# A change to a kernel

A Trainium2 kernel in raw Bass. Each change is traced through the code before it is run; then its result is given, and at the end why.

## The inputs

From the reference program:

~~~python
D_MODEL = 1024
BATCH = 1
SEQ = 128
DEPTH = 1
DEC_BATCH = 1
DEC_SEQ = 512
PAST_LEN = 128
GRID_W = 64
HEAD_DIM = 64
A_HEADS = 8
A_KV_HEADS = 2
A_WINDOW = 128
A_BLOCK = 128
B_HEADS = 8
NA_ROWS = 8
NA_COLS = 16
D_FF = -(-8 * D_MODEL // (3 * 256)) * 256
ROPE_BASE = 10000.0
RMS_EPS = 1e-6
NEG = -1e30
A_Q = A_HEADS * HEAD_DIM
A_KV = A_KV_HEADS * HEAD_DIM
B_W = B_HEADS * HEAD_DIM
D_IN = A_Q + 2 * A_KV + 3 * B_W + 2 * D_MODEL
SPLITS = [A_Q, A_Q + A_KV, A_Q + 2 * A_KV, A_Q + 2 * A_KV + B_W,
          A_Q + 2 * A_KV + 2 * B_W, A_Q + 2 * A_KV + 3 * B_W,
          A_Q + 2 * A_KV + 3 * B_W + D_MODEL]
kernel_name = "hybrid_dit_window_natten_prefix_step"
_drawn_inputs = setup_inputs
def setup_inputs(seed: int = 0) -> dict:
    key = jax.random.key(seed)
    ks = jax.random.split(key, 26)
    f32 = jnp.float32
    nrm = lambda k, s: jax.random.normal(k, s, dtype=f32)
    return {
        "x_prompt": nrm(ks[0], (BATCH, SEQ, D_MODEL)),
        "x_sample": nrm(ks[1], (DEC_BATCH, DEC_SEQ, D_MODEL)),
        "cache_a_k": nrm(ks[2], (DEC_BATCH, DEPTH, PAST_LEN, A_KV_HEADS, HEAD_DIM)),
        "cache_a_v": nrm(ks[3], (DEC_BATCH, DEPTH, PAST_LEN, A_KV_HEADS, HEAD_DIM)),
        "cache_b_k": nrm(ks[4], (DEC_BATCH, DEPTH, PAST_LEN, B_HEADS, HEAD_DIM)),
        "cache_b_v": nrm(ks[5], (DEC_BATCH, DEPTH, PAST_LEN, B_HEADS, HEAD_DIM)),
        "c": nrm(ks[6], (DEC_BATCH, D_MODEL)),
        "c_ctx": nrm(ks[7], (D_MODEL,)),
        "w_ada": nrm(ks[8], (DEPTH, D_MODEL, 6 * D_MODEL)) * (0.5 * D_MODEL ** -0.5),
        "b_ada": nrm(ks[9], (DEPTH, 6 * D_MODEL)) * 0.02,
        "g_attn": 1.0 + 0.05 * nrm(ks[10], (DEPTH, D_MODEL)),
        "w_in": nrm(ks[11], (DEPTH, D_MODEL, D_IN)) * D_MODEL ** -0.5,
        "q_norm_a": 1.0 + 0.05 * nrm(ks[12], (DEPTH, HEAD_DIM)),
        "k_norm_a": 1.0 + 0.05 * nrm(ks[13], (DEPTH, HEAD_DIM)),
        "q_norm_b": 1.0 + 0.05 * nrm(ks[14], (DEPTH, HEAD_DIM)),
        "k_norm_b": 1.0 + 0.05 * nrm(ks[15], (DEPTH, HEAD_DIM)),
        "sink_a": nrm(ks[16], (DEPTH, A_HEADS)),
        "rpb_b": 0.1 * nrm(ks[17], (DEPTH, B_HEADS, 2 * NA_ROWS - 1, 2 * NA_COLS - 1)),
        "w_out_a": nrm(ks[18], (DEPTH, A_Q, D_MODEL)) * A_Q ** -0.5,
        "w_out_b": nrm(ks[19], (DEPTH, B_W, D_MODEL)) * B_W ** -0.5,
        "w_o": nrm(ks[20], (DEPTH, D_MODEL, D_MODEL)) * D_MODEL ** -0.5,
        "g_ffn": 1.0 + 0.05 * nrm(ks[21], (DEPTH, D_MODEL)),
        "w_gate": nrm(ks[22], (DEPTH, D_MODEL, D_FF)) * D_MODEL ** -0.5,
        "w_up": nrm(ks[23], (DEPTH, D_MODEL, D_FF)) * D_MODEL ** -0.5,
        "w_down": nrm(ks[24], (DEPTH, D_FF, D_MODEL)) * D_FF ** -0.5,
    }
def setup_inputs(seed=0):
    import zlib
    import numpy as np
    out = dict(_drawn_inputs(seed))
    spreads = {}
    factors = {'cache_a_k': 7.559,
     'cache_a_v': 6.153,
     'cache_b_k': 5.789,
     'cache_b_v': 4.335,
     'q_norm_a': 8.0,
     'q_norm_b': 8.0,
     'sink_a': 64.0,
     'rpb_b': 8.0,
     'g_ffn': 3.932}
    for name, (base, spread) in spreads.items():
        noise = np.random.default_rng([zlib.crc32(name.encode()), seed]).standard_normal(out[name].shape)
        drawn = base * np.exp(spread * noise) if base else spread * noise
        out[name] = __import__('jax').numpy.asarray(drawn.astype(out[name].dtype))
    for name, factor in factors.items():
        out[name] = (out[name] * factor).astype(out[name].dtype)
    return out
~~~

## The kernel

This version passes the check below. Parts that the changes do not touch are left out, as marked.

~~~python
import numpy as np
import concourse.bass as bass
from concourse import mybir
from contextlib import ExitStack, contextmanager
P = 128
D_MODEL, D_FF = 1024, 2816
CTX, LAT = 128, 512
T = CTX + LAT
TH = T // 2
KT = D_MODEL // P
GRID_W, HD = 64, 64
ROWS = LAT // GRID_W
# ... lines 13 to 15 left out
BIG = 3.0e38
# ... lines 17 to 20 left out
RING = 4
N_QKV = 18
U_GATE = N_QKV
N_GATE = 8
N_GATE_ATT = 7
U_OUT = U_GATE + N_GATE
U_MERGE = U_OUT + 4
U_WO = U_MERGE + 12
U_FFN = U_WO + KT
FF_PARTS = [8, 8, 6]
N_UNITS = U_FFN + sum(2 * f + KT for f in FF_PARTS)
SHIFT1, SCALE1, GATE1, SHIFT2, SCALE2, GATE2 = range(6)
# ... lines 33 to 36 left out
V_BADA, V_GATTN, V_GFFN, V_GAIN, V_SINK, N_VEC = 0, 48, 56, 64, 68, 76
C_IDENT, C_HEADS, C_ONE, C_COS, C_SIN, C_MASK, N_CONST = 0, 128, 130, 131, 643, 1155, 1667
QA, KA, QB, KB, VA_T, VB_T = 0, 4, 5, 9, 13, 14
N_STAT = 13
STAT_COLS = 10
class Chain:
    def __init__(self, eng, sem):
        self.eng, self.sem, self.n, self.loop = eng, sem, 0, 0
    def mark(self, ins):
        ins.then_inc(self.sem, 1)
        self.n += 1
    def wait(self):
        self.eng.wait_ge(self.sem, self.n + self.loop)
# ... lines 50 to 58 left out
def hybrid_dit_program(nc, x_t, c_t, c_row, w_scale1, w_ada, w_main, vecs, consts, cache_ka,
# ... lines 60 to 62 left out
    ds = bass.ds
    ctx = ExitStack()
    with ctx:
        def sb(name, shape, dt=F32, scope=ctx):
            return scope.enter_context(nc.sbuf_tensor(name, shape, dt))
        def sem(name):
            return ctx.enter_context(nc.semaphore(name))
        vec = sb("vec", [P, N_VEC])
        cst = sb("cst", [P, C_COS])
        mod = sb("mod", [P, 48 * 2])
# ... lines 73 to 78 stand in the diff
        csilu = sb("csilu", [P, 4 * KT * 2])
        stat_sd = sb("stat_sd", [P, N_STAT * STAT_COLS])
        stat_r = sb("stat_r", [P, N_STAT * STAT_COLS])
        x = sb("x", [P, KT * T])
        stage = sb("stage", [P, RING, 1024])
        w_hi = sb("w_hi", [P, RING, 1024], F32R)
        w_lo = sb("w_lo", [P, RING, 1024], F32R)
        h_hi = sb("h_hi", [P, KT, T], F32R)
        h_lo = sb("h_lo", [P, KT, T], F32R)
# ... lines 88 to 102 stand in the diff
        ta, tb = scr_tile(0), scr_tile(1)
        ft = [scr_tile(4), scr_tile(5)]
        fp = [scr_tile(6), scr_tile(7)]
        with ExitStack() as s1:
            qk = sb("qk", [P, N_STAT, T], scope=s1)
# ... lines 108 to 121 left out
            cbc, junk = bb_flat[:, 0:2048], bb_flat[:, 2048:3072]
            ada1_st = ([qk[:, :, :].rearrange("p a t -> p (a t)")[:, i * 1024:(i + 1) * 1024] for i in range(8)]
                       + [vf[:, :, :].rearrange("p a t -> p (a t)")[:, i * 1024:(i + 1) * 1024] for i in range(2)])
        with ExitStack() as s2:
            y_hi = sb("y_hi", [P, KT, T], F32R, scope=s2)
            y_lo = sb("y_lo", [P, KT, T], F32R, scope=s2)
            m_hi = sb("m_hi", [P, KT, T], F32R, scope=s2)
            m_lo = sb("m_lo", [P, KT, T], F32R, scope=s2)
        ps = ctx.enter_context(nc.psum_tensor("ps", [P, 8, 512], F32))
        ident, heads1, one1 = cst[:, C_IDENT:C_IDENT + P], cst[:, C_HEADS:C_HEADS + 2], cst[:, C_ONE:C_ONE + 1]
        BC = [KA] + list(range(QB, QB + 4)) + list(range(KB, KB + 4))
        def slot_ps(s):
            return ps[:, 2 * s:2 * s + 2, 0:TH]
# ... lines 135 to 141 stand in the diff
        bias_in = [sem(f"bias_in{i}") for i in range(4)]
        ada1_in = [sem(f"ada1_in{i}") for i in range(ADA1_SLOTS)]
        ada2_in = [sem(f"ada2_in{i}") for i in range(ADA2_SLOTS)]
        cbc_in = sem("cbc_in")
# ... lines 146 to 148 left out
        eps_set = sem("eps_set")
        c_tanh = sem("c_tanh")
        c_ready = sem("c_ready")
        ada_pe = sem("ada_pe")
        ada_dve = sem("ada_dve")
        mod1 = sem("mod1")
# ... lines 155 to 160 stand in the diff
        hi_done, lo_done, pe_unit = sem("hi_done"), sem("lo_done"), sem("pe_unit")
        act_read = sem("act_read")
        dve_read = sem("dve_read")
        qsq_done, ss_done, stat_sqrt, stat_ready = (sem(n) for n in ("qsq_done", "ss_done", "stat_sqrt", "stat_ready"))
# ... lines 165 to 171 left out
        cb_tanh, cbc_ready, m32_done, mhi_done, m_ready = (sem(n) for n in ("cb_tanh", "cbc_ready", "m32_done", "mhi_done", "m_ready"))
# ... lines 173 to 232 left out
        def load_x(eng, k):
            eng.dma_start(x[:, k * T:(k + 1) * T], x_t[:, k, :]).then_inc(x_in[k], 16)
        block = ctx.enter_context(nc.Block())
        @block.sync
        def _(sp):
            def load_unit(u, slot):
                sp.dma_start(stage[:, slot, :], w_main[u, :, :]).then_inc(stage_in[slot], 16)
            def load_pair(k):
                for m, src in enumerate((w_scale1[k, :, :], w_ada[k, :, :])):
                    slot = (2 * k + m) % ADA1_SLOTS
# ... lines 243 to 289 left out
            with sp.Fori(0, n4) as i:
                for j in range(RING):
                    u = U_WO + j
                    sp.wait_ge(lo_done, i * RING + (u - RING + 1))
                    sp.dma_start(stage[:, u % RING, :], w_main[ds(i * RING + u, 1), :, :].rearrange("a p n -> p (a n)")
                                 ).then_inc(stage_in[u % RING], 16)
            for u in range(U_WO + n4 * RING, N_UNITS):
                load_next(u)
            for n in range(KT):
                sp.wait_ge(y_done, n + 1)
                sp.dma_start(y_t[:, n, :], x[:, n * T:(n + 1) * T]).then_inc(out_y, 16)
            sp.wait_ge(out_kv, 64)
            sp.wait_ge(out_y, 16 * KT)
# ... lines 303 to 309 stand in the diff
                    pool.wait_ge(bc_done, i - 3)
                r = stat_r[:, tile * STAT_COLS:(tile + 1) * STAT_COLS].unsqueeze(2).to_broadcast([P, STAT_COLS, HD])
                nc.gpsimd.tensor_copy(r_wide[i % 4].rearrange("p (c d) -> p c d", d=HD), r).then_inc(wide_done, 1)
        @block.scalar
        def _(act):
            own = Chain(act, act_own)
            def split_hi(u, slot):
# ... lines 317 to 365 stand in the diff
                act.dma_start(dst, src).then_inc(cache_in, 16)
            split_hi(3, 3)
            for u in range(N_QKV):
                slot = u % 3 if u < VB_T else u % 2
# ... lines 370 to 378 stand in the diff
                    fn, kw, dst = ACT.Copy, {}, vf[:, u - VA_T, :]
                if u <= KA or u == VA_T:
                    act.activation(halves(dst), src[:, :, 0:TH], fn, **kw).then_inc(act_read, 1)
                else:
                    act.activation(dst[:, 0:CTX], src[:, 0, 0:CTX], fn, **kw)
                    r0 = (TH - CTX) // GRID_W
                    act.activation(grid_cols(dst)[:, 0:r0, :],
                                   src[:, 0, CTX:TH].rearrange("p (r c) -> p r c", c=GRID_W), fn, **kw)
                    act.activation(grid_cols(dst)[:, r0:ROWS, :],
                                   src[:, 1, 0:TH].rearrange("p (r c) -> p r c", c=GRID_W), fn, **kw).then_inc(act_read, 1)
                split_hi(u + RING, u % RING)
                if u == VA_T:
                    act.wait_ge(ss_done, N_STAT)
                    act.activation(stat_sd[:, :], ps[:, 7, 0:N_STAT * STAT_COLS], ACT.Sqrt, bias=eps,
                                   scale=1.0 / HD).then_inc(stat_sqrt, 1)
# ... lines 394 to 411 left out
            def exps(r):
# ... lines 413 to 417 left out
                ins = act.activation(e_sb[r % 2][:, lo:hi], s_neg[r % 2][:, lo:hi], ACT.Exp,
                                     bias=nmax[:, r % 4:r % 4 + 1], scale=-1.0, accum_out=rsum[:, r % 4:r % 4 + 1])
                if mixer == "A":
                    head = V_SINK + t + 4 * hh
                    ins = act.activation(esink[:, r % 4:r % 4 + 1], vec[:, head:head + 1], ACT.Exp,
                                         bias=nmax[:, r % 4:r % 4 + 1])
# ... lines 424 to 427 left out
            def copy_pt(r):
# ... lines 429 to 432 left out
                whole = sum(n == P for _, n, _ in parts) * P
# ... lines 434 to 457 left out
            for n in range(KT):
                if n < 4:
                    u, merged = U_OUT + n, gates[2 * n]
                else:
                    u, merged = U_MERGE + 3 * (n - 4), ta
                    for m, dst in ((0, ta), (1, tb)):
                        act.wait_ge(pe_unit, u + 1)
                        if n > 4:
                            act.wait_ge(m_ready, n)
                        act.activation(halves(dst), slot_ps(m), ACT.Tanh, scale=0.5).then_inc(act_read, 1)
                        split_hi(u + RING, u % RING)
                        u += 1
                act.wait_ge(pe_unit, u + 1)
# ... lines 471 to 485 stand in the diff
                    for j in range(2):
                        s = 2 * j
                        act.wait_ge(pe_unit, i * 4 + (u0 + 2 * j + 1))
                        act.activation(halves(ft[j]), slot_ps(s), ACT.Tanh, scale=0.5).then_inc(tanh_done, 1)
                        split_hi(i * 4 + (u0 + 2 * j + RING), (u0 + 2 * j) % RING)
                        act.wait_ge(pe_unit, i * 4 + (u0 + 2 * j + 2))
                        split_hi(i * 4 + (u0 + 2 * j + 1 + RING), (u0 + 2 * j + 1) % RING)
                        act.wait_ge(a32_done, i * 2 + (f0 + j + 1))
                        act.activation(y_hi[:, ds(i * 2 + j, 1), :].rearrange("p a t -> p (a t)"), fp[j],
                                       ACT.Copy).then_inc(ahi_done, 1)
# ... lines 496 to 498 left out
                with act.Fori(0, turns) as i:
                    for j in range(4):
                        act.wait_ge(pe_unit, i * 4 + (u0 + j + 1))
                        split_hi(i * 4 + (u0 + j + RING), (u0 + j) % RING)
                u0 += KT
        @block.vector
        def _(dve):
            own = Chain(dve, dve_own)
            def split_lo(u, slot):
# ... lines 508 to 525 stand in the diff
            own.wait()
            dve.tensor_scalar(csilu[:, 2 * KT:4 * KT], csilu[:, 2 * KT:4 * KT], 0.5, None, ALU.mult).then_inc(c_ready, 1)
            dve.wait_ge(cb_tanh, 1)
# ... lines 529 to 547 stand in the diff
                    dve.wait_ge(ada_dve, n)
                ins = dve.tensor_tensor_reduce(out=unit if v else junk, in0=unit, in1=cbc[:, v * 1024:(v + 1) * 1024],
                                               scale=1.0, scalar=vec[:, V_BADA + tile:V_BADA + tile + 1],
                                               op0=ALU.mult, op1=ALU.add, accum_out=mod[:, 2 * tile + v:2 * tile + v + 1])
                if v:
                    ins.then_inc(ada_dve, 1)
            def ada2_part(a, v):
# ... lines 555 to 577 stand in the diff
                own.mark(dve.stream_shuffle(rope_s, lat, [(i + 16) % 32 for i in range(32)]))
                own.wait()
                own.mark(dve.tensor_tensor(rope_m, rope_s, sin[:, :], ALU.mult))
                own.mark(dve.tensor_tensor(lat, lat, cos[:, :], ALU.mult))
                own.wait()
                dve.tensor_tensor(lat, lat, rope_m, ALU.add).then_inc(rope_done, 1)
            def use_broadcast(i, tile, m):
                dve.wait_ge(bc_done, 3 * (i // 3) + 3)
                dst = qk[:, tile, :]
                dve.tensor_tensor(dst[:, 0:CTX], dst[:, 0:CTX], ps[:, 7, m * P:(m + 1) * P], ALU.mult)
                if tile == KA:
                    ins = dve.tensor_tensor(dst[:, CTX:T], dst[:, CTX:T], ps[:, 4 + m, :], ALU.mult)
                else:
                    ins = dve.tensor_tensor(grid_cols(dst), grid_cols(dst),
# ... lines 592 to 620 left out
            def negate_scores(r):
# ... lines 622 to 624 left out
                if mixer == "A":
                    col = (QA + t) * STAT_COLS + 2 * blk + hh
                    head = t + 4 * hh
                    add, scale, init = amask[:, lo:hi], stat_r[:, col:col + 1], nsink[:, head:head + 1]
                else:
                    if blk and not hh:
                        dve.wait_ge(bias_in[blk - 1], 16 * (t + 1))
                    add, scale, init = bb[:, max(blk - 1, 0), hh, lo:hi], -1.0, BIG
# ... lines 633 to 651 left out
            def take_output(r):
# ... lines 653 to 660 left out
                else:
                    w = P // ROWS
                    dst = y[:, CTX:T].rearrange("p (r c) -> p r c", r=ROWS)[:, :, (blk - 1) * w:blk * w]
# ... lines 664 to 670 left out
            for r in range(N_RB):
# ... lines 672 to 677 left out
                if ada2_sum(r):
                    ada2_part(*ada2_sum(r))
                    if ada2_sum(r) == (N_ADA2 - 1, 1):
                        dve.wait_ge(ada_dve, KT + N_ADA2)
                        dve.memset(bb[:, :, :, 0:128], 0.0).then_inc(bb_zero, 1)
                        for v in range(2):
                            at = 2 * KT * SCALE2 + v
                            ins = dve.scalar_tensor_tensor(out=gain[:, 16 + v:32:2], in0=mod[:, at:at + 2 * KT - 1:2],
# ... lines 686 to 696 left out
            for n in range(KT):
                if n < 4:
                    u, ga, gb, s = U_OUT + n, gates[2 * n], gates[2 * n + 1], (0, 2)[n % 2]
                    read = U_GATE + N_GATE
                else:
                    u, ga, gb, s = U_MERGE + 3 * (n - 4), ta, tb, 2
                    read = U_GATE + N_GATE + 2 * (n - 3)
# ... lines 704 to 706 left out
                dve.wait_ge(act_read, read)
                dve.wait_ge(pe_unit, u + 1)
                for dst, slot in ((ga, s), (gb, s + 1)):
                    ins = dve.scalar_tensor_tensor(out=halves(dst), in0=halves(dst), scalar=1.0, in1=slot_ps(slot),
                                                   op0=ALU.add, op1=ALU.mult)
                ins.then_inc(dve_read, 1)
                dve.wait_ge(dve_read, n + 1)
                dve.tensor_tensor(ga, ga, gb, ALU.add).then_inc(m32_done, 1)
                split_lo(u + RING, u % RING)
# ... lines 716 to 723 stand in the diff
                    dst = x[:, ds(n * T + t0, b - a)]
                    ins = dve.scalar_tensor_tensor(out=dst, in0=ps[:, 2 * slot + half, a:b], scalar=mod[:, ds(g + kind, 1)],
# ... lines 726 to 741 stand in the diff
                    for j in range(2):
                        s = 2 * j
                        dve.wait_ge(tanh_done, i * 2 + (f0 + j + 1))
                        own.mark(dve.scalar_tensor_tensor(out=halves(ft[j]), in0=halves(ft[j]), scalar=1.0, in1=slot_ps(s),
                                                          op0=ALU.add, op1=ALU.mult))
                        split_lo(i * 4 + (u0 + 2 * j + RING), (u0 + 2 * j) % RING)
                        dve.wait_ge(pe_unit, i * 4 + (u0 + 2 * j + 2))
                        own.wait()
                        dve.scalar_tensor_tensor(out=halves(fp[j]), in0=slot_ps(s + 1), scalar=0.5, in1=halves(ft[j]),
                                                 op0=ALU.mult, op1=ALU.mult).then_inc(a32_done, 1)
# ... lines 752 to 769 left out
        def _(pe):
            def k_products(out, w_slot, wk, r_hi, r_lo, rk, start, stop):
                w = slice(wk * P, (wk + 1) * P)
                for n, (wt, rt) in enumerate(((w_hi, r_hi), (w_hi, r_lo), (w_lo, r_hi))):
                    for half in range(2):
                        ins = pe.matmul(out[:, half, :], wt[:, w_slot, w], rt[:, rk, half * TH:(half + 1) * TH],
                                        start=start and n == 0, stop=stop and n == 2)
                return ins
            def unit(slot, w_slot, r_hi, r_lo, nk=KT, before=None):
                for k in range(nk):
                    if before:
# ... lines 781 to 797 stand in the diff
                    before(k)
                    for s, w in zip(slots, w_slots):
                        ins = k_products(slot_ps(s), w, k, r_hi, r_lo, k, k == 0, k == nk - 1)
                        if k == nk - 1:
                            ins.then_inc(pe_unit, 1)
            def scale1(k):
                slot = 2 * k % ADA1_SLOTS
                pe.wait_ge(ada1_in[slot], 16 * (1 + 2 * k // ADA1_SLOTS))
                if k >= 2:
                    pe.wait_ge(mod1, k - 1)
                for j in range(KT):
# ... lines 809 to 816 stand in the diff
            pe.wait_ge(lo_done, 3)
            for k in range(KT):
                if k + 1 < KT:
                    scale1(k + 1)
                pe.wait_ge(h_ready, k + 1)
                for u in range(3):
                    ins = k_products(slot_ps(u), u, k, h_hi, h_lo, k, k == 0, k == KT - 1)
                    if k == KT - 1:
                        ins.then_inc(pe_unit, 1)
            def tile_stats(i):
# ... lines 827 to 833 stand in the diff
                if rnd:
                    pe.wait_ge(bc_used, 3 * rnd)
                else:
                    pe.wait_ge(act_read, VA_T - 1)
                for m in range(3):
                    i = 3 * rnd + m
                    pe.wait_ge(wide_done, i + 1)
                    for c in range(5):
# ... lines 842 to 855 stand in the diff
                    broadcasts(u - VB_T)
            for i in range(5):
                pe.wait_ge(act_read, VA_T + i + 1)
# ... lines 859 to 863 left out
                src = vf[:, i, :]
# ... lines 865 to 926 left out
            for n in range(KT):
# ... lines 928 to 933 left out
                else:
                    u, s = U_MERGE + 3 * (n - 4), 2
                    for m in range(2):
                        pe.wait_ge(lo_done, u + 1)
                        if n == 4:
                            pe.wait_ge(dve_read, 3)
                        else:
                            pe.wait_ge(act_read, U_GATE + N_GATE + 2 * (n - 5) + m + 1)
                        unit(m, u % RING, h_hi, h_lo).then_inc(pe_unit, 1)
                        u += 1
                    pe.wait_ge(dve_read, n)
                pe.wait_ge(lo_done, u + 1)
                for k in range(KT):
                    if n == 0:
                        pe.wait_ge(y_ready, k + 1)
                    ins = k_products(slot_ps(s + k // 4), u % RING, k, y_hi, y_lo, k, k % 4 == 0, k % 4 == 3)
# ... lines 950 to 975 stand in the diff
                    for j in range(2):
                        f = i * 2 + (2 * skip + j)
                        for m in range(2):
                            pe.wait_ge(lo_done, i * 4 + (u0 + 4 * skip + 2 * j + m + 1))
                            if m == 0:
                                if part == 0:
                                    pe.wait_ge(a32_done, f - 1)
                                else:
                                    pe.wait_ge(dve_read, read - 2 + 2 * j)
                                    pe.wait_ge(a32_done, i * 2 + (f0 + j - 1))
                            unit(2 * j + m, (u0 + 2 * j + m) % RING, h_hi, h_lo).then_inc(pe_unit, 1)
# ... lines 987 to 1008 left out
def _main_units(w_in, w_out_a, w_out_b, w_o, w_gate, w_up, w_down):
# ... lines 1010 to 1020 left out
    gate, up, f0 = _tiles(w_gate), _tiles(w_up), 0
# ... lines 1022 to 1026 left out
def _constants(dtype):
    out = np.zeros((P, N_CONST), dtype)
    tok = np.arange(LAT)
    half = HD // 4
# ... lines 1031 to 1095 left out
        args.append(nc.dram_tensor(name, v.shape, mybir.dt.from_np(v.dtype), kind="ExternalInput").ap())
    for name, shape in outs.items():
        args.append(nc.dram_tensor(name, shape, mybir.dt.from_np(f), kind="ExternalOutput").ap())
# ... lines 1099 to 1105 left out
~~~

## The check

Each version is built for the chip and then run in the instruction-level simulator with its race detector on. The run must end, and the outputs must be finite and agree with the reference within bounds. A version can fail by a data race, a semaphore race, a deadlock, NaN or inf, wrong values, a read of memory that it has not written, or a refusal by the build. The simulator fills memory that was never written with NaN and refuses most reads of bytes that still belong to an earlier tile.

## Change 1, to the kernel above

~~~diff
--- before.py
+++ after.py
@@ -73,6 +73,7 @@
         gain = sb("gain", [P, 2 * KT * 2])
         small = sb("small", [P, 64])
         eps, rms_sd, rms_r = small[:, 0:1], small[:, 1:6], small[:, 6:11]
+        rms2_sd, rms2_r = small[:, 40:46], small[:, 46:52]
         nsink = small[:, 11:19]
         nmax, rsum, esink, tot, rinv = (small[:, 20 + 4 * i:24 + 4 * i] for i in range(5))
         scale_b = sb("scale_b", [P, KT])
@@ -88,15 +89,17 @@
         scr = sb("scr", [P, 10 * T])
         def scr_tile(i):
             return scr[:, i * T:(i + 1) * T]
-        sq = [scr_tile(0), scr_tile(1)]
-        acc, rbc = scr_tile(2), scr_tile(3)
+        sq = [scr_tile(i) for i in (0, 1, 2, 4)]
+        rbc = scr_tile(3)
         xn = [scr_tile(4), scr_tile(5)]
         h32 = [scr_tile(6), scr_tile(7)]
+        sq2 = [scr[:, i * TH:(i + 1) * TH] for i in range(4)]
+        acc = scr_tile(2)
         s_neg = [scr[:, i * 512:(i + 1) * 512] for i in (0, 1)]
         e_sb = [scr[:, i * 512:(i + 1) * 512] for i in (2, 3)]
         p_sb = [scr[:, i * 512:(i + 1) * 512] for i in (4, 5)]
         pt_sb = [scr[:, i * 512:(i + 1) * 512] for i in (6, 7)]
-        qsq = [scr[:, 4096 + i * T:4096 + (i + 1) * T] for i in (0, 1)]
+        qsq = [scr[:, 4096 + i * T:4096 + (i + 1) * T] for i in range(3)]
         rope_s, rope_m = scr[:, 0:512], scr[:, 512:1024]
         r_wide = [scr[:, 1024 + i * T:1024 + (i + 1) * T] for i in range(4)]
         cb_t = scr[:, 3200:5248]
@@ -135,7 +138,7 @@
         def halves(tile):
             return tile.rearrange("p (a b) -> p a b", a=2)
         consts_in = sem("consts_in")
-        c_in = sem("c_in")
+        c_in, cst_in = sem("c_in"), sem("cst_in")
         x_in = [sem(f"x_in{i}") for i in range(KT)]
         cache_in = sem("cache_in")
         stage_in = [sem(f"stage_in{i}") for i in range(RING)]
@@ -155,6 +158,7 @@
         mod2 = sem("mod2")
         sq_done = sem("sq_done")
         sum_done = sem("sum_done")
+        x1_done, sum2_done, wo_half = sem("x1_done"), sem("sum2_done"), sem("wo_half")
         rms_ss, rms_sqrt, rms_rec, rms_bc, rbc_done = (sem(n) for n in
                                                        ("rms_ss", "rms_sqrt", "rms_rec", "rms_bc", "rbc_done"))
         xn_done, h32_done, hhi_done, h_ready = (sem(n) for n in ("xn_done", "h32_done", "hhi_done", "h_ready"))
@@ -303,7 +307,6 @@
         @block.gpsimd
         def _(pool):
             nc.gpsimd.memset(eps, RMS_EPS).then_inc(eps_set, 1)
-            nc.gpsimd.memset(acc, 0.0).then_inc(eps_set, 1)
             pool.wait_ge(stat_ready, 1)
             for i, tile in enumerate(BC):
                 if i >= 4:
@@ -317,49 +320,49 @@
                 use = (u - slot) * (16 // RING) + 16
                 act.wait_ge(stage_in[slot], use)
                 act.activation(w_hi[:, slot, :], stage[:, slot, :], ACT.Copy).then_inc(hi_done, 1)
-            def rms(r):
-                act.wait_ge(eps_set, 1)
-                act.wait_ge(rms_ss, r + 1)
-                act.activation(rms_sd, ps[:, 7, 0:5], ACT.Sqrt, bias=eps, scale=1.0 / D_MODEL).then_inc(rms_sqrt, 1)
-                act.wait_ge(rms_bc, r + 1)
-                act.activation(rbc[:, CTX:T], ps[:, 6, :], ACT.Copy)
-                act.activation(rbc[:, 0:CTX], ps[:, 7, 0:CTX], ACT.Copy).then_inc(rbc_done, 1)
-            def modulate(r):
-                if r:
-                    act.wait_ge(mod2, 1)
-                shift = (SHIFT1, SHIFT2)[r] * KT
-                for k in range(KT):
-                    act.wait_ge(xn_done, KT * r + k + 1)
-                    if not r:
-                        act.wait_ge(mod1, k + 1)
-                    if k >= 2:
-                        act.wait_ge(h_ready, KT * r + k - 1)
-                    for kind, cols in ((0, slice(0, CTX)), (1, slice(CTX, T))):
-                        g, s = (r * KT + k) * 2 + kind, (shift + k) * 2 + kind
-                        ins = act.activation(h32[k % 2][:, cols], xn[k % 2][:, cols], ACT.Identity,
-                                             bias=mod[:, s:s + 1], scale=gain[:, g:g + 1])
-                    ins.then_inc(h32_done, 1)
-                    act.wait_ge(h32_done, KT * r + k + 1)
-                    act.activation(h_hi[:, k, :], h32[k % 2], ACT.Copy).then_inc(hhi_done, 1)
+            def h_tile(n, k, norm, cols):
+                act.wait_ge(xn_done, n + 1)
+                if n % KT >= 2:
+                    act.wait_ge(h_ready, n - 1)
+                shift = (SHIFT1, SHIFT2)[norm] * KT
+                for kind, part in ((0, slice(0, CTX)), (1, slice(max(cols.start, CTX), cols.stop))):
+                    if cols.start >= CTX and not kind:
+                        continue
+                    g, s = (norm * KT + k) * 2 + kind, (shift + k) * 2 + kind
+                    ins = act.activation(h32[k % 2][:, part], xn[k % 2][:, part], ACT.Identity,
+                                         bias=mod[:, s:s + 1], scale=gain[:, g:g + 1])
+                ins.then_inc(h32_done, 1)
+                act.wait_ge(h32_done, n + 1)
+                act.activation(h_hi[:, k, cols], h32[k % 2][:, cols], ACT.Copy).then_inc(hhi_done, 1)
             act.dma_start(csilu[:, 0:2 * KT], c_t).then_inc(c_in, 16)
+            act.dma_start(cst[:, :], consts[:, 0:C_COS]).then_inc(cst_in, 16)
+            load_x(act, 1)
+            load_x(act, 3)
             act.dma_start(cbc, c_row.partition_broadcast(P)).then_inc(cbc_in, 16)
+            load_x(act, 5)
+            load_x(act, 7)
             act.dma_start(vec[:, :], vecs).then_inc(consts_in, 16)
-            act.dma_start(cst[:, :], consts[:, 0:C_COS]).then_inc(consts_in, 16)
-            for k in range(1, KT, 2):
-                load_x(act, k)
             act.wait_ge(c_in, 16)
             act.activation(csilu[:, 2 * KT:4 * KT], csilu[:, 0:2 * KT], ACT.Tanh, scale=0.5).then_inc(c_tanh, 1)
-            act.wait_ge(cbc_in, 16)
-            act.activation(cb_t, cbc, ACT.Tanh, scale=0.5).then_inc(cb_tanh, 1)
             for k in range(KT):
+                if k == 4:
+                    act.wait_ge(cbc_in, 16)
+                    act.activation(cb_t, cbc, ACT.Tanh, scale=0.5).then_inc(cb_tanh, 1)
                 act.wait_ge(x_in[k], 16)
-                if k >= 2:
-                    act.wait_ge(sum_done, k - 1)
-                act.activation(sq[k % 2], x[:, k * T:(k + 1) * T], ACT.Square).then_inc(sq_done, 1)
-            rms(0)
+                if k >= 4:
+                    act.wait_ge(sum_done, k - 3)
+                act.activation(sq[k % 4], x[:, k * T:(k + 1) * T], ACT.Square).then_inc(sq_done, 1)
+            act.wait_ge(eps_set, 1)
+            act.wait_ge(sum_done, KT)
+            act.activation(rms_sd, ps[:, 0:5, 0], ACT.Sqrt, bias=eps, scale=1.0 / D_MODEL).then_inc(rms_sqrt, 1)
             for u in range(3):
                 split_hi(u, u)
-            modulate(0)
+            act.wait_ge(rms_bc, 1)
+            act.activation(rbc[:, CTX:T], ps[:, 6, :], ACT.Copy)
+            act.activation(rbc[:, 0:CTX], ps[:, 7, 0:CTX], ACT.Copy).then_inc(rbc_done, 1)
+            for k in range(KT):
+                act.wait_ge(mod1, k + 1)
+                h_tile(k, k, 0, slice(0, T))
             for dst, src in ((cos[:, :], consts[:, C_COS:C_COS + LAT]), (sin[:, :], consts[:, C_SIN:C_SIN + LAT]),
                              (amask[:, :], consts[:, C_MASK:C_MASK + 512]), (cka[:, :], cache_ka), (cva[:, :], cache_va),
                              (ckb[:, :, :], cache_kb), (cvb[:, :], cache_vb)):
@@ -370,9 +373,9 @@
                 act.wait_ge(pe_unit, u + 1)
                 src = ps[:, 2 * slot:2 * slot + 2, :]
                 if u < VA_T:
-                    if u >= 2:
-                        act.wait_ge(ss_done, u - 1)
-                    act.activation(halves(qsq[u % 2]), src[:, :, 0:TH], ACT.Square).then_inc(qsq_done, 1)
+                    if u >= 3:
+                        act.wait_ge(ss_done, u - 2)
+                    act.activation(halves(qsq[u % 3]), src[:, :, 0:TH], ACT.Square).then_inc(qsq_done, 1)
                     col = V_GAIN + (0 if u < KA else 1 if u == KA else 2 if u < KB else 3)
                     fn, kw, dst = ACT.Identity, dict(scale=vec[:, col:col + 1]), qk[:, u, :]
                 else:
@@ -471,15 +474,53 @@
                 split_hi(u + RING, u % RING)
                 act.wait_ge(m32_done, n + 1)
                 act.activation(m_hi[:, n, :], merged, ACT.Copy, scale=0.5).then_inc(mhi_done, 1)
-            with act.Fori(0, 2) as i:
-                for j in range(4):
-                    act.wait_ge(pe_unit, i * 4 + (U_WO + j + 1))
-                    split_hi(i * 4 + (U_WO + j + RING), (U_WO + j) % RING)
-                    act.wait_ge(dve_read, i * 4 + (KT + j + 1))
-                    act.wait_ge(sum_done, i * 4 + (KT + j - 1))
-                    act.activation(sq[j % 2], x[:, ds((i * 4 + j) * T, T)], ACT.Square).then_inc(sq_done, 1)
-            rms(1)
-            modulate(1)
+            for j in range(4):
+                act.wait_ge(pe_unit, U_WO + j + 1)
+                split_hi(U_WO + j + RING, (U_WO + j) % RING)
+                act.wait_ge(dve_read, KT + j + 1)
+                if j >= 2:
+                    act.wait_ge(sum2_done, j - 1)
+                act.activation(scr_tile(j % 2), x[:, j * T:(j + 1) * T], ACT.Square).then_inc(sq_done, 1)
+            def square_half(half, n):
+                i = 4 * half + n - 4
+                act.wait_ge(x1_done, i + 1)
+                act.wait_ge(sum2_done, 4 + i - 3 if half else 2 + (i + 2) // 2)
+                act.activation(sq2[i % 4], x[:, n * T + half * TH:n * T + (half + 1) * TH], ACT.Square).then_inc(sq_done, 1)
+            def root(half):
+                act.wait_ge(rms_ss, 2 + half)
+                bank, c = half, 3 * half
+                act.activation(rms2_sd[:, c:c + 2], ps[:, bank, 0:2], ACT.Sqrt, bias=eps, scale=1.0 / D_MODEL)
+                act.activation(rms2_sd[0:TH - 2 * P, c + 2:c + 3], ps[0:TH - 2 * P, bank, 2:3], ACT.Sqrt,
+                               bias=eps[0:TH - 2 * P, :], scale=1.0 / D_MODEL).then_inc(rms_sqrt, 1)
+            def spread(half):
+                act.wait_ge(rms_bc, 2 + half)
+                act.activation(rbc[:, half * TH:(half + 1) * TH], ps[:, 2 + half, 0:TH], ACT.Copy).then_inc(rbc_done, 1)
+            def split_ffn(u):
+                act.wait_ge(pe_unit, u - RING + 1)
+                split_hi(u, u % RING)
+            def h_half(half, ks):
+                for k in ks:
+                    h_tile(KT * (1 + half) + k, k, 1, slice(half * TH, (half + 1) * TH))
+            for n in range(4, KT):
+                square_half(0, n)
+            act.wait_ge(mod2, 1)
+            root(0)
+            split_ffn(U_FFN)
+            spread(0)
+            h_half(0, (0, 1, 2))
+            split_ffn(U_FFN + 1)
+            square_half(1, 4)
+            h_half(0, (3, 4))
+            square_half(1, 5)
+            h_half(0, (5,))
+            split_ffn(U_FFN + 2)
+            h_half(0, (6, 7))
+            square_half(1, 6)
+            square_half(1, 7)
+            split_ffn(U_FFN + 3)
+            root(1)
+            spread(1)
+            h_half(1, range(KT))
             u0, f0 = U_FFN, 0
             for part, nf in enumerate(FF_PARTS):
                 with act.Fori(0, nf // 2) as i:
@@ -508,18 +549,13 @@
                 dve.wait_ge(hi_done, u + 1)
                 dve.tensor_tensor(w_lo[:, slot, :], stage[:, slot, :], w_hi[:, slot, :].bitcast(F32),
                                   ALU.subtract).then_inc(lo_done, 1)
-            def rms_scale(r):
-                dve.wait_ge(rms_sqrt, r + 1)
-                dve.reciprocal(rms_r, rms_sd).then_inc(rms_rec, 1)
-            def rms_apply(r):
-                dve.wait_ge(rbc_done, r + 1)
-                for k in range(KT + 1):
-                    if k < KT:
-                        dve.tensor_tensor(xn[k % 2], x[:, k * T:(k + 1) * T], rbc, ALU.mult).then_inc(xn_done, 1)
-                    if k:
-                        dve.wait_ge(hhi_done, KT * r + k)
-                        dve.tensor_tensor(h_lo[:, k - 1, :], h32[(k - 1) % 2], h_hi[:, k - 1, :].bitcast(F32),
-                                          ALU.subtract).then_inc(h_ready, 1)
+            def x_scaled(n, k, cols):
+                dve.tensor_tensor(xn[k % 2][:, cols], x[:, k * T + cols.start:k * T + cols.stop], rbc[:, cols],
+                                  ALU.mult).then_inc(xn_done, 1)
+            def h_low(n, k, cols):
+                dve.wait_ge(hhi_done, n + 1)
+                dve.tensor_tensor(h_lo[:, k, cols], h32[k % 2][:, cols], h_hi[:, k, cols].bitcast(F32),
+                                  ALU.subtract).then_inc(h_ready, 1)
             dve.wait_ge(c_tanh, 1)
             own.mark(dve.scalar_tensor_tensor(out=csilu[:, 2 * KT:4 * KT], in0=csilu[:, 2 * KT:4 * KT], scalar=1.0,
                                               in1=csilu[:, 0:2 * KT], op0=ALU.add, op1=ALU.mult))
@@ -529,19 +565,12 @@
             own.mark(dve.scalar_tensor_tensor(out=cbc, in0=cb_t, scalar=1.0, in1=cbc, op0=ALU.add, op1=ALU.mult))
             own.wait()
             own.mark(dve.tensor_scalar(cbc, cbc, 0.5, None, ALU.mult))
-            dve.wait_ge(consts_in, 32)
+            dve.wait_ge(consts_in, 16)
             dve.tensor_scalar(nsink, vec[:, V_SINK:V_SINK + 8], -1.0, None, ALU.mult)
             bias1 = V_BADA + SCALE1 * KT
             own.mark(dve.tensor_scalar(scale_b[:, :], vec[:, bias1:bias1 + KT], 1.0, None, ALU.add))
-            dve.wait_ge(eps_set, 2)
-            for k in range(KT):
-                dve.wait_ge(sq_done, k + 1)
-                if k:
-                    dve.wait_ge(sum_done, k)
-                dve.tensor_tensor(acc, acc, sq[k % 2], ALU.add).then_inc(sum_done, 1)
-            rms_scale(0)
-            for u in range(3):
-                split_lo(u, u)
+            dve.wait_ge(rms_sqrt, 1)
+            dve.reciprocal(rms_r, rms_sd).then_inc(rms_rec, 1)
             own.wait()
             def ada_sum(n, tile, unit, v):
                 if n and not v:
@@ -555,23 +584,25 @@
                 if not v:
                     dve.wait_ge(ada2_in[ada2_slot(a)], ada2_arrived(a))
                 ada_sum(KT + a, 2 * KT + a, ada2_unit(a), v)
+            whole = slice(0, T)
             for k in range(KT + 1):
                 if k < KT:
                     slot = (2 * k + 1) % ADA1_SLOTS
                     dve.wait_ge(ada1_in[slot], 16 * (1 + 2 * k // ADA1_SLOTS))
                     ada_sum(k, k, ada1_st[slot], 0)
                     ada_sum(k, k, ada1_st[slot], 1)
+                if k == 0:
+                    for u in range(3):
+                        split_lo(u, u)
                 if k:
-                    dve.wait_ge(hhi_done, k)
-                    dve.tensor_tensor(h_lo[:, k - 1, :], h32[(k - 1) % 2], h_hi[:, k - 1, :].bitcast(F32),
-                                      ALU.subtract).then_inc(h_ready, 1)
+                    h_low(k - 1, k - 1, whole)
                 if k < KT:
                     dve.wait_ge(ada_pe, k + 1)
                     dve.tensor_scalar(gain[:, 2 * k:2 * k + 2], ps[:, 6 + k % 2, 0:2], scale_b[:, k:k + 1],
                                       vec[:, V_GATTN + k:V_GATTN + k + 1], ALU.add, ALU.mult).then_inc(mod1, 1)
                     if not k:
                         dve.wait_ge(rbc_done, 1)
-                    dve.tensor_tensor(xn[k % 2], x[:, k * T:(k + 1) * T], rbc, ALU.mult).then_inc(xn_done, 1)
+                    x_scaled(k, k, whole)
             split_lo(3, 3)
             def rope(tile):
                 lat = qk[:, tile, CTX:T]
@@ -716,8 +747,6 @@
                 dve.wait_ge(mhi_done, n + 1)
                 dve.scalar_tensor_tensor(out=m_lo[:, n, :], in0=ga, scalar=0.5, in1=m_hi[:, n, :].bitcast(F32),
                                          op0=ALU.mult, op1=ALU.subtract).then_inc(m_ready, 1)
-            own.mark(dve.memset(acc, 0.0))
-            own.wait()
             def add_gated(n, slot, gate):
                 g = (gate * KT + n) * 2
                 for half, a, b, t0, kind in ((0, 0, CTX, 0, 0), (0, CTX, TH, CTX, 1), (1, 0, TH, TH, 1)):
@@ -726,16 +755,70 @@
                                                    in1=dst, op0=ALU.mult, op1=ALU.add)
                 return ins
             dve.wait_ge(xr_in, 16)
-            with dve.Fori(0, 2) as i:
-                for j in range(4):
-                    split_lo(i * 4 + (U_WO + j + RING), (U_WO + j) % RING)
-                    dve.wait_ge(pe_unit, i * 4 + (U_WO + j + 1))
-                    add_gated(i * 4 + j, j, GATE1).then_inc(dve_read, 1)
-                    dve.wait_ge(sq_done, i * 4 + (KT + j + 1))
-                    dve.wait_ge(sum_done, i * 4 + (KT + j))
-                    dve.tensor_tensor(acc, acc, sq[j % 2], ALU.add).then_inc(sum_done, 1)
-            rms_scale(1)
-            rms_apply(1)
+            for j in range(4):
+                split_lo(U_WO + j + RING, (U_WO + j) % RING)
+                dve.wait_ge(pe_unit, U_WO + j + 1)
+                add_gated(j, j, GATE1).then_inc(dve_read, 1)
+                dve.wait_ge(sq_done, KT + j + 1)
+                if j == 1:
+                    dve.tensor_tensor(acc, scr_tile(0), scr_tile(1), ALU.add).then_inc(sum2_done, 2)
+                elif j > 1:
+                    dve.wait_ge(sum2_done, j)
+                    dve.tensor_tensor(acc, acc, scr_tile(j % 2), ALU.add).then_inc(sum2_done, 1)
+            def add_half(half, n):
+                slot = n - 4
+                dve.wait_ge(*((pe_unit, U_WO + n + 1) if half else (wo_half, n - 3)))
+                for t0, t1, kind in (((0, CTX, 0), (CTX, TH, 1)) if not half else ((0, TH, 1),)):
+                    at = n * T + half * TH
+                    g = (GATE1 * KT + n) * 2 + kind
+                    dst = x[:, at + t0:at + t1]
+                    ins = dve.scalar_tensor_tensor(out=dst, in0=ps[:, 2 * slot + half, t0:t1], scalar=mod[:, g:g + 1],
+                                                   in1=dst, op0=ALU.mult, op1=ALU.add)
+                ins.then_inc(x1_done, 1)
+            def sum_half(half, n):
+                i = 4 * half + n - 4
+                dve.wait_ge(sq_done, KT + 4 + i + 1)
+                dve.wait_ge(sum2_done, 4 + i)
+                a = acc[:, half * TH:(half + 1) * TH]
+                dve.tensor_tensor(a, a, sq2[i % 4], ALU.add).then_inc(sum2_done, 1)
+            def inverse(half):
+                dve.wait_ge(rms_sqrt, 2 + half)
+                c = 3 * half
+                dve.reciprocal(rms2_r[:, c:c + 2], rms2_sd[:, c:c + 2])
+                dve.reciprocal(rms2_r[0:TH - 2 * P, c + 2:c + 3], rms2_sd[0:TH - 2 * P, c + 2:c + 3]).then_inc(rms_rec, 1)
+            def h_half(half, ks):
+                for k in ks:
+                    n = KT * (1 + half) + k
+                    if k < KT:
+                        x_scaled(n, k, slice(half * TH, (half + 1) * TH))
+                    if k:
+                        h_low(n - 1, k - 1, slice(half * TH, (half + 1) * TH))
+            add_half(0, 4)
+            for n in range(5, KT):
+                add_half(0, n)
+                sum_half(0, n - 1)
+            sum_half(0, 7)
+            inverse(0)
+            add_half(1, 4)
+            split_lo(U_FFN, U_FFN % RING)
+            dve.wait_ge(rbc_done, 2)
+            h_half(0, (0, 1, 2, 3))
+            split_lo(U_FFN + 1, (U_FFN + 1) % RING)
+            add_half(1, 5)
+            sum_half(1, 4)
+            h_half(0, (4, 5))
+            add_half(1, 6)
+            sum_half(1, 5)
+            h_half(0, (6,))
+            split_lo(U_FFN + 2, (U_FFN + 2) % RING)
+            h_half(0, (7, 8))
+            sum_half(1, 6)
+            add_half(1, 7)
+            sum_half(1, 7)
+            split_lo(U_FFN + 3, (U_FFN + 3) % RING)
+            inverse(1)
+            dve.wait_ge(rbc_done, 3)
+            h_half(1, range(KT + 1))
             u0, f0, read = U_FFN, 0, 2 * KT
             for part, nf in enumerate(FF_PARTS):
                 with own.fori(nf // 2, 2) as i:
@@ -781,17 +864,20 @@
                         before(k)
                     ins = k_products(slot_ps(slot), w_slot, k, r_hi, r_lo, k, k == 0, k == nk - 1)
                 return ins
-            def rms_stats(r):
-                pe.wait_ge(sum_done, KT * (r + 1))
-                pe.wait_ge(consts_in, 32)
-                for c in range(5):
-                    ins = pe.matmul(ps[:, 7, c:c + 1], acc[:, c * P:(c + 1) * P], one1, start=True, stop=True)
+            def rms2_stats(half):
+                pe.wait_ge(sum2_done, 4 * (half + 2))
+                for c in range(3):
+                    n = min(P, TH - c * P)
+                    at = half * TH + c * P
+                    ins = pe.matmul(ps[0:n, half, c:c + 1], acc[:, at:at + n], one1, start=True, stop=True)
                 ins.then_inc(rms_ss, 1)
-            def rms_broadcast(r):
-                pe.wait_ge(rms_rec, r + 1)
-                for c in (1, 2, 3, 4, 0):
-                    out = ps[:, 7, 0:P] if c == 0 else ps[:, 6, (c - 1) * P:c * P]
-                    ins = pe.matmul(out, rms_r[:, c:c + 1].to_broadcast([P, P]), ident, start=True, stop=True)
+            def rms2_broadcast(half):
+                pe.wait_ge(rms_rec, 2 + half)
+                for c in range(3):
+                    n = min(P, TH - c * P)
+                    ins = pe.matmul(ps[:, 2 + half, c * P:c * P + n],
+                                    rms2_r[0:n, 3 * half + c:3 * half + c + 1].to_broadcast([n, P]),
+                                    ident[0:n, 0:n], start=True, stop=True)
                 ins.then_inc(rms_bc, 1)
             def pair(slots, w_slots, r_hi, r_lo, nk, before):
                 for k in range(nk):
@@ -809,8 +895,17 @@
                     ins = pe.matmul(ps[:, 6 + k % 2, 0:2], ada1_st[slot][:, j * P:(j + 1) * P],
                                     csilu[:, 2 * KT + 2 * j:2 * KT + 2 * j + 2], start=j == 0, stop=j == KT - 1)
                 ins.then_inc(ada_pe, 1)
-            rms_stats(0)
-            rms_broadcast(0)
+            pe.wait_ge(cst_in, 16)
+            for k in range(KT):
+                pe.wait_ge(sq_done, k + 1)
+                for c in range(5):
+                    ins = pe.matmul(ps[:, c, 0:1], sq[k % 4][:, c * P:(c + 1) * P], one1, start=k == 0, stop=k == KT - 1)
+                ins.then_inc(sum_done, 1)
+            pe.wait_ge(rms_rec, 1)
+            for c in (1, 2, 3, 4, 0):
+                out = ps[:, 7, 0:P] if c == 0 else ps[:, 6, (c - 1) * P:c * P]
+                ins = pe.matmul(out, rms_r[:, c:c + 1].to_broadcast([P, P]), ident, start=True, stop=True)
+            ins.then_inc(rms_bc, 1)
             pe.wait_ge(c_ready, 1)
             pe.wait_ge(rbc_done, 1)
             scale1(0)
@@ -827,7 +922,7 @@
                 pe.wait_ge(qsq_done, i + 1)
                 for c in range(5):
                     at = i * STAT_COLS + 2 * c
-                    ins = pe.matmul(ps[:, 7, at:at + 2], qsq[i % 2][:, c * P:(c + 1) * P], heads1, start=True, stop=True)
+                    ins = pe.matmul(ps[:, 7, at:at + 2], qsq[i % 3][:, c * P:(c + 1) * P], heads1, start=True, stop=True)
                 ins.then_inc(ss_done, 1)
             def broadcasts(rnd):
                 pe.wait_ge(stat_ready, 1)
@@ -842,14 +937,15 @@
                         out = ps[:, 7, m * P:(m + 1) * P] if c == 0 else ps[:, 4 + m, (c - 1) * P:c * P]
                         ins = pe.matmul(out, r_wide[i % 4][:, c * P:(c + 1) * P], ident, start=True, stop=True)
                     ins.then_inc(bc_done, 1)
-            pe.wait_ge(mod1, KT)
-            tile_stats(0)
-            tile_stats(1)
             for u in range(3, N_QKV):
                 slot = u % 3 if u < VB_T else u % 2
                 pe.wait_ge(lo_done, u + 1)
                 pe.wait_ge(act_read, u - 2 if u < VB_T else u - 1)
                 unit(slot, u % RING, h_hi, h_lo).then_inc(pe_unit, 1)
+                if u == 3:
+                    pe.wait_ge(mod1, KT)
+                    tile_stats(0)
+                    tile_stats(1)
                 if u - 1 < N_STAT:
                     tile_stats(u - 1)
                 if VB_T <= u < N_QKV - 1:
@@ -950,26 +1046,48 @@
                 ins.then_inc(pe_unit, 1)
             m_arrives = lambda k: pe.wait_ge(m_ready, k + 1)
             pe.wait_ge(act_read, U_GATE + N_GATE + 8)
-            with pe.Fori(0, 2) as i:
-                pe.wait_ge(lo_done, i * 4 + (U_WO + 2))
-                pe.wait_ge(dve_read, i * 4 + (KT - 2))
-                pair((0, 1), (U_WO % RING, (U_WO + 1) % RING), m_hi, m_lo, KT, m_arrives)
-                for j in (2, 3):
-                    pe.wait_ge(lo_done, i * 4 + (U_WO + j + 1))
-                    pe.wait_ge(dve_read, i * 4 + (KT + j - 1 if j == 3 else KT))
-                    unit(j, (U_WO + j) % RING, m_hi, m_lo).then_inc(pe_unit, 1)
-            pe.wait_ge(dve_read, 2 * KT)
-            rms_stats(1)
-            rms_broadcast(1)
-            u0, f0, read = U_FFN, 0, 2 * KT
-            pe.wait_ge(lo_done, u0 + 4)
-            pe.wait_ge(rbc_done, 2)
-            for k in range(KT):
-                pe.wait_ge(h_ready, KT + k + 1)
-                for s in range(4):
-                    ins = k_products(slot_ps(s), (u0 + s) % RING, k, h_hi, h_lo, k, k == 0, k == KT - 1)
-                    if k == KT - 1:
+            pe.wait_ge(lo_done, U_WO + 2)
+            pe.wait_ge(dve_read, KT)
+            pair((0, 1), (U_WO % RING, (U_WO + 1) % RING), m_hi, m_lo, KT, m_arrives)
+            for j in (2, 3):
+                pe.wait_ge(lo_done, U_WO + j + 1)
+                unit(j, (U_WO + j) % RING, m_hi, m_lo).then_inc(pe_unit, 1)
+            def half_unit(slot, half, u, r_hi, r_lo, before=None, middle=None):
+                for k in range(KT):
+                    if before:
+                        before(k)
+                    w = slice(k * P, (k + 1) * P)
+                    for n, (wt, rt) in enumerate(((w_hi, r_hi), (w_hi, r_lo), (w_lo, r_hi))):
+                        ins = pe.matmul(ps[:, 2 * slot + half, 0:TH], wt[:, u % RING, w],
+                                        rt[:, k, half * TH:(half + 1) * TH],
+                                        start=k == 0 and n == 0, stop=k == KT - 1 and n == 2)
+                    if middle and k == 3:
+                        middle()
+                return ins
+            for half in range(2):
+                for j in range(4):
+                    if not half:
+                        pe.wait_ge(lo_done, U_WO + 4 + j + 1)
+                        pe.wait_ge(dve_read, KT + j + 1)
+                    middle = None
+                    if half and j == 1:
+                        middle = lambda: (pe.wait_ge(x1_done, 2), rms2_broadcast(0))
+                    ins = half_unit(j, half, U_WO + 4 + j, m_hi, m_lo, middle=middle)
+                    ins.then_inc(pe_unit if half else wo_half, 1)
+                    if half and j == 0:
+                        rms2_stats(0)
+            u0, f0, read = U_FFN, 0, KT + 4
+            for half in range(2):
+                for j in range(4):
+                    if not half:
+                        pe.wait_ge(lo_done, U_FFN + j + 1)
+                    before = (lambda k: pe.wait_ge(h_ready, KT * (1 + half) + k + 1)) if j == 0 else None
+                    middle = (lambda: rms2_stats(1)) if not half and j == 0 else None
+                    ins = half_unit(j, half, U_FFN + j, h_hi, h_lo, before, middle)
+                    if half:
                         ins.then_inc(pe_unit, 1)
+                    elif j == 0:
+                        rms2_broadcast(1)
             for part, nf in enumerate(FF_PARTS):
                 turns, skip = (nf // 2 - 1, 1) if part == 0 else (nf // 2, 0)
                 with pe.Fori(0, turns) as i:
~~~

### Trace

1. Hunks in order.
   - `small` gains `rms2_sd` (40:46) and `rms2_r` (46:52).
   - `sq` becomes scr tiles 0, 1, 2, 4; `acc` stays on tile 2; `sq2` is four 320-column pieces; `qsq` has three slots.
   - New semaphores are `cst_in`, `x1_done`, `sum2_done`, `wo_half`.
   - Pool loses the `acc` memset.
   - ACT: `rms`/`modulate` become `h_tile`, inline first-norm code, `square_half`, `root`, `spread`, `split_ffn`, `h_half`; DMAs are reordered and the `qsq` waits shift by one.
   - DVE: `acc` sums leave the first norm; `add_half`, `sum_half`, `inverse`, `h_half` replace the second norm.
   - PE: first-norm sums go to banks 0..4 column 0, `tile_stats(0/1)` move after unit 3, and `rms2_stats`, `rms2_broadcast`, `half_unit` are added; `read` is `KT + 4`.

2. Scratch and names. T=640 and TH=320. Tiles 0, 1, 2, 4 are columns 0..1920 and 2560..3200; `cb_t` is 3200..5248. Does a square land on `cb_t`? Tile 4 stops at 3200, so the two only touch at an edge. `small` columns 20..39 hold nmax to rinv, so 40..51 are separate from every printed slice and inside 64. `qsq[2]` is 5376..6016 of 6400, in range.

3. First norm, k=0, 4, 7. ACT writes `sq[k % 4]` and increments `sq_done`. For k=4 it first has `act.wait_ge(sum_done, k - 3)`, value 1, which PE's last matmul of k=0 raises. For k=7 it needs 4. PE has `pe.wait_ge(cst_in, 16)` before `one1`, and `sq_done` k+1 before each tile. The five accumulations sit in five banks, so no `start` clears another group's bits; the Trainium skill's PSUM page says the zero region on this chip is one bank by quadrants. ACT then waits `sum_done` 8 and reads `ps[:, 0:5, 0]`, [128, 5], into `rms_sd`. The count `rms_sqrt` becomes 1. DVE waits 1 and raises `rms_rec` to 1; PE waits 1 and raises `rms_bc` to 1; ACT copies and raises `rbc_done` to 1. DVE's `cb_tanh` wait depends only on ACT reaching k=4, which needs one PE sum. No cycle here.

4. Does `xn[0]` (tile 4) overwrite `sq[3]` early? DVE writes it after `dve.wait_ge(rbc_done, 1)`, which follows PE's sums. Units 0..2 take banks 0..5; PE has already waited `rms_rec` 1, after ACT's read of banks 0..4. `consts_in` now holds only `vec`, matching `dve.wait_ge(consts_in, 16)`. The moved `split_lo` 0..2 comes before DVE waits `ada_pe` 1, which PE raises before its `lo_done` 3 wait.

5. QKV. ACT squares u=0, 1, 2 with no wait and u=3 after `ss_done` 1. PE's unit 3 needs `act_read` 1, raised at u=0; then `tile_stats(0)`, `(1)`, `(2)` follow. ACT u=3 needs `pe_unit` 4, raised before those. A middle trip, u=8: `ss_done` 6 comes from `tile_stats(5)` after unit 6. The last is `tile_stats(12)` after unit 13. This resolves.

6. W_o, first four tiles. U_WO=42 and U_FFN=50. PE waits `dve_read` 8, then runs 42..45. DVE raises `dve_read` to 9..12. `sum2_done`: at j=1 the first add raises it by 2, then 3, 4. ACT j=2 needs 1 and j=3 needs 2, both after the add that read tiles 0 and 1. For an increment of 2 from a compute engine, the skill overview's rule is compute semaphores by 1. Is that a refusal? DMAs use `then_inc` with 16 through the same call, and the skill does not say that the builder rejects another value, so this stays a small open risk.

7. W_o halves. Half 0 writes banks 0, 2, 4, 6 after `dve_read` KT+j+1; half 1 writes banks 1, 3, 5, 7. `add_half(0, 4)` needs `wo_half` 1. `square_half(0, 4)`: i=0, `x1_done` 1, `sum2_done` 3, after the j=2 add that last read tile 0. i=2 needs 4, after j=3's read of tile 1. i=4 needs 5, after `sum_half(0, 4)`. The `sum_half` calls take `sum2_done` to 8 for half 0. `rms2_stats(0)` waits `4 * (half + 2)` = 8, so it runs, after unit (half 1, j=0).

8. Now the counts of the second norm's handshake, each started from what the first norm leaves. `rms_sqrt`, `rms_rec`, `rms_bc` and `rbc_done` are each 1, and the second norm waits 2 + half for `rms_sqrt`, `rms_rec`, `rms_bc`, with `rbc_done` 2 and 3. Those agree. And `rms_ss`? The old `rms_stats(0)` raised it once in the first norm. That function is removed. The new first-norm PE code ends with `ins.then_inc(sum_done, 1)`, and ACT waits `sum_done` there instead. So `rms_ss` is 0 after the first norm.

9. The only printed increment left is in `rms2_stats`: `ins.then_inc(rms_ss, 1)`. After `rms2_stats(0)` the value is 1. ACT's `root(0)` has `act.wait_ge(rms_ss, 2 + half)`, which is 2. Could the second increment come independently? It comes from `rms2_stats(1)`, which PE issues as the `middle` of the FFN's first half unit, after `half_unit(1, 1, U_WO + 5, ...)`. That earlier unit's own `middle` holds `rms2_broadcast(0)`, with `pe.wait_ge(rms_rec, 2)`.

10. Following that wait: `rms_rec` 2 comes from DVE `inverse(0)`, after `dve.wait_ge(rms_sqrt, 2)`; `rms_sqrt` 2 comes from ACT's second instruction in `root(0)`, which is behind `rms_ss` 2. PE stands at k=3 of (half 1, j=1), DVE in `inverse(0)`, ACT in `root(0)`. All three queues take their waits in program order, so nothing releases them. Every printed use of `rms_ss` is in code this diff shows; no left-out line is printed that raises it.

11. Remaining places, briefly. `h_tile` at n=10 waits `h_ready` 9, which frees `h32[0]`; half 1 at n=16 uses columns 320..640, disjoint from half 0's. The broadcast for half 0 writes bank 2 after `x1_done` 2, DVE's read of that bank. PE's `read = KT + 4` agrees with 12 increments. DVE still sets `read` to `2 * KT`; any use of it would be in lines left out, and is not judged.

12. Weighing. The stuck triangle ACT–PE–DVE is met on every schedule, as a semaphore count that cannot reach 2. No earlier race or illegal operand was found; the increment by 2 is only a minor doubt about the build, and the DVE `read` would come later. The forecast is a hang at the second norm, with ACT waiting on `rms_ss`.

Verdict before the run: it deadlocks (chance of passing: 3 in 100).

### Result

The version deadlocked.

~~~text
DeadlockException: Deadlock detected!
simulate(): machine quiescent with 54 timeline(s) still parked — deadlock:
  core 0 I-1271: parked on SemWait { wait: SyncWait { sync_type: semaphore, id: 151, ant_name: Some("rms_ss"), wait_mode: sem_ge_imm, wait_value: Some(2), wait_reg: None }, receive_overhead_ns: 8 }
  core 0 I-2932: parked on SemWait { wait: SyncWait { sync_type: semaphore, id: 152, ant_name: Some("rms_sqrt"), wait_mode: sem_ge_imm, wait_value: Some(2), wait_reg: None }, receive_overhead_ns: 7 }
[cut]
~~~

## Trying a fix

Steps 8 to 10 found this: I-1271 is parked on `rms_ss` at 2, and I-2932 on `rms_sqrt` at 2, behind it; the rest is cut. `root` must count from 0. DVE's `read` carries a similar stale base: `dve_read` is now `KT + 4` there, and any left-out use would likely be a wait.

~~~diff
--- before.py
+++ after.py
@@ -488,5 +488,5 @@
                 act.activation(sq2[i % 4], x[:, n * T + half * TH:n * T + (half + 1) * TH], ACT.Square).then_inc(sq_done, 1)
             def root(half):
-                act.wait_ge(rms_ss, 2 + half)
+                act.wait_ge(rms_ss, 1 + half)
                 bank, c = half, 3 * half
                 act.activation(rms2_sd[:, c:c + 2], ps[:, bank, 0:2], ACT.Sqrt, bias=eps, scale=1.0 / D_MODEL)
@@ -820,5 +820,5 @@
             dve.wait_ge(rbc_done, 3)
             h_half(1, range(KT + 1))
-            u0, f0, read = U_FFN, 0, 2 * KT
+            u0, f0, read = U_FFN, 0, KT + 4
             for part, nf in enumerate(FF_PARTS):
                 with own.fori(nf // 2, 2) as i:
~~~

`rms2_stats(0)` raises `rms_ss` to 1 for `root(0)` and `rms2_stats(1)` raises it to 2 for `root(1)`, so each root follows its own sums. The remaining half-tile handshakes resolve in order, and the banks reused for statistics and broadcasts have been read. The risk is DVE's `read`, if left-out lines use it: a lower base cannot block a wait, but could weaken one. Both `read` bases now match twelve `dve_read` increments, so a pass is likelier. Chance of passing: 80 in 100.

The patched version passed the check.

The run confirms the new threshold on `rms_ss` and the handshakes behind it; the patched version was not run on a chip. The first hunk cures the fault: each root waits for its own half's sums, with no overlap or part of the change given up. DVE's `read = KT + 4` rests on a guess at left-out lines.

## Why change 1 failed

A wait can end only if increments that do not themselves depend on it reach its threshold, and it guards a piece of work only if the count cannot reach the threshold before that work is done: semaphore arithmetic, taken from the code. Before the change `rms_stats(0)` supplied the first increment, so a second-norm wait for one more was right.

A chip would hang too (not run): the Trainium skill's page on debugging hangs lists an unsatisfiable set of semaphore waits as a cause.

The trace in hindsight. The forecast was right, and steps 8 to 10 decided it. One detail of step 3 is false: it says that DVE's `cb_tanh` wait needs one PE sum, but the Tanh that raises `cb_tanh` stands before the `sum_done` wait of k=4, so it needs only `cbc_in` and ACT's earlier work. The finding of no cycle there still holds. Step 6 left open whether `then_inc(sum2_done, 2)` is refused; the failing version was built and simulated, and the patched version passes with that line, so neither the build nor the simulator rejects it, which says nothing of the chip. Step 11 left DVE's `read = 2 * KT` unjudged; the patched version changed it together with the `rms_ss` threshold. Step 9's reliance on the omitted lines to hold no other increment of `rms_ss` agrees with the result.

To carry over. When a change removes a block that raised a shared semaphore in an earlier phase, recount from zero every later threshold on it; sibling semaphores of the same handshake may keep their first increment while one loses it.
